# A change to a kernel

A Trainium2 kernel in Tile for eight cores. Each change is traced through the code before it is run; then its result is given, and at the end why.

## The inputs

From the reference program:

~~~python
D_MODEL = 1024
BATCH = 1
SEQ = 512
DEPTH = 4
N_MIXERS = 3
GRID_W = 64
D_FF = -(-8 * D_MODEL // (3 * 256)) * 256
NORM_EPS = 1e-6
NEG_INF = -1e30
QBLK = 128
A_GROUPS = ((128, 1), (512, 4), (2048, 16))
A_NG = len(A_GROUPS)
A_HEAD_DIM = 64
A_HEADS = D_MODEL // A_HEAD_DIM
A_QKV = 3 * A_NG * A_HEADS * A_HEAD_DIM
B_HEAD_DIM = 128
B_HEADS = D_MODEL // B_HEAD_DIM
B_KV_HEADS = 2
B_ROPE_THETA = 10000.0
B_QKV = (B_HEADS + 2 * B_KV_HEADS) * B_HEAD_DIM
C_HEADS = 16
C_Q_LORA = 384
C_KV_LORA = 256
C_NOPE = 64
C_ROPE = 32
C_V = 64
C_ROPE_THETA = 10000.0
C_IN = C_Q_LORA + C_KV_LORA + C_ROPE
N_A = (DEPTH + 2) // 3
N_B = (DEPTH + 1) // 3
N_C = DEPTH // 3
kernel_name = 'hybrid_dilated_axial_mla_encoder'
_drawn_inputs = setup_float32
def setup_float32(seed: int = 0) -> dict:
    key = jax.random.key(0)
    ks = jax.random.split(key, 20)
    f32 = jnp.float32
    def w(k, shape, fan_in):
        return jax.random.normal(k, shape, f32) * (fan_in ** -0.5)
    def g(k, shape):
        return 1.0 + 0.05 * jax.random.normal(k, shape, f32)
    return {
        'x': jax.random.normal(ks[0], (BATCH, SEQ, D_MODEL), f32),
        'norm_mix_pre': g(ks[1], (DEPTH, D_MODEL)),
        'norm_mix_post': g(ks[2], (DEPTH, D_MODEL)),
        'norm_ffn_pre': g(ks[3], (DEPTH, D_MODEL)),
        'norm_ffn_post': g(ks[4], (DEPTH, D_MODEL)),
        'ffn_wg': w(ks[5], (DEPTH, D_MODEL, D_FF), D_MODEL),
        'ffn_wu': w(ks[6], (DEPTH, D_MODEL, D_FF), D_MODEL),
        'ffn_wd': w(ks[7], (DEPTH, D_FF, D_MODEL), D_FF),
        'a_wqkv': w(ks[8], (N_A, D_MODEL, A_QKV), D_MODEL),
        'a_wo': w(ks[9], (N_A, A_HEADS * A_HEAD_DIM, D_MODEL), A_HEADS * A_HEAD_DIM),
        'b_wqkv': w(ks[10], (N_B, D_MODEL, B_QKV), D_MODEL),
        'b_qnorm': g(ks[11], (N_B, B_HEAD_DIM)),
        'b_knorm': g(ks[12], (N_B, B_HEAD_DIM)),
        'b_wo': w(ks[13], (N_B, B_HEADS * B_HEAD_DIM, D_MODEL), B_HEADS * B_HEAD_DIM),
        'c_win': w(ks[14], (N_C, D_MODEL, C_IN), D_MODEL),
        'c_qnorm': g(ks[15], (N_C, C_Q_LORA)),
        'c_kvnorm': g(ks[16], (N_C, C_KV_LORA)),
        'c_wuq': w(ks[17], (N_C, C_Q_LORA, C_HEADS * (C_NOPE + C_ROPE)), C_Q_LORA),
        'c_wukv': w(ks[18], (N_C, C_KV_LORA, C_HEADS * (C_NOPE + C_V)), C_KV_LORA),
        'c_wo': w(ks[19], (N_C, C_HEADS * C_V, D_MODEL), C_HEADS * C_V),
    }
def setup_float32(seed=0):
    import zlib
    import numpy as np
    out = dict(_drawn_inputs(seed))
    spreads = {}
    factors = {'b_knorm': 2.848, 'c_qnorm': 8.0}
    for name, (base, spread) in spreads.items():
        noise = np.random.default_rng([zlib.crc32(name.encode()), seed]).standard_normal(out[name].shape)
        drawn = base * np.exp(spread * noise) if base else spread * noise
        out[name] = __import__('jax').numpy.asarray(drawn.astype(out[name].dtype))
    for name, factor in factors.items():
        out[name] = (out[name] * factor).astype(out[name].dtype)
    return out
def setup_inputs():
    return {k: jnp.asarray(v).astype(jnp.bfloat16) for k, v in setup_float32(0).items()}
~~~

## The kernel

This version passes the check below. Parts that the changes do not touch are left out, as marked.

~~~python
import numpy as np
import ml_dtypes
import concourse.bass as bass
from concourse import mybir
BF = mybir.dt.bfloat16
H = mybir.dt.float16
F32 = mybir.dt.float32
I32 = mybir.dt.int32
ACT = mybir.ActivationFunctionType
ALU = mybir.AluOpType
AX = mybir.AxisListType
GROUPS = [list(range(8))]
EPS = 1e-6
DEPTH = 4
FF = 352
def input_shard_spec():
    ax = ("core_a", "core_b", "hbm")
    return {
        "x": (None, ax, None),
        "ffn_wg": (None, None, ax),
        "ffn_wu": (None, None, ax),
        "ffn_wd": (None, ax, None),
        "c_wuq": (None, None, ax),
        "c_wukv": (None, None, ax),
    }
def _bf(a):
    return np.ascontiguousarray(np.asarray(a, dtype=np.float32)).astype(ml_dtypes.bfloat16)
def _hf(a):
    return np.ascontiguousarray(np.asarray(a, dtype=np.float32)).astype(np.float16)
def _pos_tokens():
    p = np.arange(512)
    s, rr, R, i = p // 256, (p // 128) % 2, (p // 16) % 8, p % 16
    return 64 * R + 4 * i + 2 * s + rr
NEG = -60000.0
def _tables():
# ... lines 36 to 58 left out
    for a, pp in enumerate((pos // 64, pos % 64)):
        ang = pp[:, None] * fr[None, :]
        for pr in range(2):
            sli = slice(a * 64 + pr * 32, a * 64 + pr * 32 + 32)
            bc[:, sli] = np.cos(ang)
            bs[:, sli] = np.sin(ang) * (-1 if pr == 0 else 1)
    bc = bc.reshape(4, 128, 128).transpose(1, 0, 2)
    bs = bs.reshape(4, 128, 128).transpose(1, 0, 2)
# ... lines 67 to 77 left out
    return dict(dist=_bf(dist), slopes=slopes, bc=_hf(bc), bs=_hf(bs), cq=_hf(cq), ck=ck,
                ident=_bf(np.eye(128)), identh=_hf(np.eye(128)))
def kernel(tc, ins, outs):
    nc = tc.nc
    T = _tables()
    dr = {k: nc.inline_tensor(v, name="tab_" + k) for k, v in T.items()}
    pid = nc.sync.partition_id()
    with (
        tc.sbuf_pool(name="const", bufs=1) as cp,
        tc.sbuf_pool(name="wts", bufs=1) as wp,
        tc.sbuf_pool(name="work", bufs=2) as kp,
        tc.psum_pool(name="ps", bufs=2) as pp,
        tc.manual_schedule(engines={mybir.EngineType.PE, mybir.EngineType.Activation,
                                    mybir.EngineType.DVE, mybir.EngineType.SP}),
    ):
        V, S, PE = nc.vector, nc.scalar, nc.tensor
        def bank(name, shape=(128, 512), dt=F32, tag="t"):
            return pp.tile(list(shape), dt, name=name, tag=tag, bufs=2 if tag == "t" else 1)
        def bank2(name, shape=(128, 1024)):
            return pp.tile(list(shape), F32, name=name, tag="s", bufs=2)
        anchor = [None]
        def mm(*a, **k):
            anchor[0] = PE.matmul(*a, **k)
        queue, done, credit = [], set(), [0.0]
        clock, hold, events, tasks = [0.0], [0.0], {}, []
        def post(key, lat):
            events[key] = clock[0] + lat
        def spawn(gen, prio, lat=0.0):
            tasks.append([prio, clock[0] + lat, gen, None])
            tasks.sort(key=lambda x: x[0])
        def keep_warm(us):
            n = int(us * 0.85 / 0.135)
            if n > 0:
                ps = bank("warm", (128, 256))
                for _ in range(n):
                    PE.matmul(ps[:], ones[:], warm[:], start=True, stop=True)
        def drive():
            while tasks:
                best, soon = None, None
                for x in tasks:
                    if x[3] is not None:
                        if x[3] not in events:
                            continue
                        x[1], x[3] = max(x[1], events[x[3]]), None
                    if x[1] <= clock[0]:
                        best = x
                        break
                    soon = x[1] if soon is None else min(soon, x[1])
                if best is None:
                    if any(x[0] == 100 and x[3] is not None for x in tasks):
                        keep_warm(soon - clock[0])
                    clock[0] = soon
                    continue
                try:
                    y = next(best[2])
                except StopIteration:
                    tasks.remove(best)
                    continue
                if isinstance(y, str):
                    best[3] = y
                else:
                    clock[0] += y[0]
                    best[1] = clock[0] + y[1]
                    if best[0] == 100:
                        feed(sum(y))
        def run(entry):
            for d in entry[2]():
                if anchor[0] is not None:
                    tc.add_manual_dep(
                        d.ins, anchor[0].ins.name,
                        mybir.DependencyInfo(mybir.DependencyClass.Sync, mybir.DependencyReason.DATA),
                        reason="pace the loads")
        def feed(us):
            credit[0] = min(credit[0] + us * 0.9, 1.5)
            if clock[0] < hold[0]:
                return
            while queue and credit[0] > 0 and (queue[0][1] is None or queue[0][1] in done):
                e = queue.pop(0)
                credit[0] -= e[3]
                run(e)
        def need(key):
            while any(e[0] == key for e in queue):
                run(queue.pop(0))
        def later(key, after, cost, fn):
            queue.append((key, after, fn, cost))
        W, made = {}, {}
        def wtile(key, shape, tag, bufs=1, dt=BF):
            if key not in W:
                W[key] = wp.tile(list(shape), dt, name=key, tag=tag, bufs=bufs)
            return W[key]
        def q_aqkv(l, after=None):
            src = ins["a_wqkv"][l].rearrange("(f p) (c n) -> p f c n", p=128, n=1024)
            for k in (0, 3, 1, 4, 2, 5, 6, 7, 8):
                def fn(k=k):
                    t = wtile(f"aw{l}", [128, 9, 8, 128], "aw")
                    return [nc.sync.dma_start(out=t[:, k], in_=src[:, :, k, bass.ds(pid * 128, 128)])]
                later(f"aqkv{l}", after, 1.5, fn)
        def q_wo(l, src, after=None):
            v = src.rearrange("(f p) n -> p f n", p=128)
            for k in range(8):
                def fn(k=k):
                    t = wtile(f"wo{l}", [128, 8, 1024], "wo", 2)
                    return [nc.sync.dma_start(out=t[:, k, :], in_=v[:, k, :])]
                later(f"wo{l}", after, 0.8, fn)
        def q_ffn(l, after=None):
# ... lines 183 to 185 left out
                    def fn(k=k, hf=hf, v=v):
                        t = wtile(f"{k}{l}", [128, 8, FF], k, 2)
                        return [nc.sync.dma_start(out=t[:, 4 * hf:4 * hf + 4, :], in_=v[:, 4 * hf:4 * hf + 4, :])]
                    later(f"ffn{l}", after, 1.1, fn)
            for m in range(3):
                def fn(m=m):
                    M = 128 if m < 2 else 96
                    t = wtile(f"wd{l}", [128, 3, 1024], "wd", 2)
                    return [nc.sync.dma_start(out=t[0:M, m, :], in_=ins["ffn_wd"][l, m * 128:m * 128 + M])]
                later(f"ffn{l}", after, 0.8, fn)
        def q_const(key, shape, dt, srcs, cost=0.4, after=None):
            def fn():
                t = W[key] = cp.tile(list(shape), dt, name=key)
                return [nc.sync.dma_start(out=o(t), in_=i) for o, i in srcs]
            later(key, after, cost, fn)
        def full(t):
            return t[:]
        xin = kp.tile([64, 1024], BF, name="xin", tag="dsnd")
        nc.sync.dma_start(out=xin[:], in_=ins["x"][0])
        ident = cp.tile([128, 128], BF, name="ident")
        nc.scalar.dma_start(out=ident[:], in_=dr["ident"][:, :])
        S.preload_act_table_set("natural_log_exp_and_others")
        grows = cp.tile([128, 128], BF, name="grows")
# ... lines 209 to 211 left out
        ones = cp.tile([128, 128], BF, name="ones")
        V.memset(ones[:], 1.0)
        warm = cp.tile([128, 256], BF, name="warm")
        V.memset(warm[:], 1.0)
        epst = cp.tile([128, 1], F32, name="epst")
        V.memset(epst[:], EPS)
        onet = cp.tile([128, 1], F32, name="onet")
        V.memset(onet[:], 1.0)
        csnd = [cp.tile([128, 2, 16, 6], H, name=f"csnd{s}") for s in range(2)]
# ... lines 221 to 223 left out
        for _ in range(2):
            run(queue.pop(0))
        def load_dist():
            W["dist"] = kp.tile([128, 2304], BF, name="dist", tag="rc", bufs=1)
            return [nc.sync.dma_start(out=W["dist"][:], in_=dr["dist"][:, :])]
# ... lines 229 to 236 left out
            def fn(c=c, off=off):
                t = wtile("bcw", [128, 8, 1088], "aw")
                return [nc.sync.dma_start(out=t[:, :, 704 + c * 128:704 + (c + 1) * 128], in_=bsrc[:, :, bass.ds(off, 128)])]
# ... lines 240 to 249 left out
            def fn(k=k):
                t = W["bcw"]
                return [nc.sync.dma_start(out=t[:, 2 * k:2 * k + 2, 0:672], in_=wsrc[:, 2 * k:2 * k + 2, :])]
# ... lines 253 to 265 left out
        h_res = cp.tile([128, 2, 8, 32], F32, name="h_res")
        def coll(out, in_, stream=None, **kw):
            with tc.collective(replica_groups=GROUPS, shared_outs=[out], sems=1, stream=stream) as cc:
                inc = cc.remote_dma_broadcast_einops(out, in_, remote_sem=cc.sems[0], **kw)
                cc.wait_inc(cc.sems[0], inc, acquire=[out])
        def rsqrt(out, ms, n):
            S.activation(out, ms, ACT.Ln, bias=epst[0:out.shape[0], :], scale=1.0 / n)
            S.activation(out, out, ACT.Exp, scale=-0.5)
        def gain(a, l):
            return gains[:, a, l, :].unsqueeze(2).to_broadcast([128, 8, 32])
        def square(src, name):
            sq = kp.tile([128, 8, 32], BF, name=name + "sq", tag="sq")
            S.activation(sq[:], src, ACT.Square)
            return sq
        def mean_r(sq, ms, name):
            for f in range(8):
                mm(ms, ones[:], sq[:, f, :], start=(f == 0), stop=(f == 7))
            r = kp.tile([128, 32], F32, name=name + "r", tag="nr")
            rsqrt(r[:], ms, 1024)
            return r[:].unsqueeze(1).to_broadcast([128, 8, 32])
        def post_norm(ps, s, a, l, ms, name, out=None):
            sq = square(ps, name)
            yg = kp.tile([128, 8, 32], F32, name=name + "yg", tag="yg")
            V.tensor_tensor(yg[:], ps, gain(a, l), ALU.mult)
            yield 0.0, 0.5
            r = mean_r(sq, ms, name)
            V.tensor_tensor(yg[:], yg[:], r, ALU.mult)
            V.tensor_tensor(h_res[:, s] if out is None else out, yg[:], h_res[:, s], ALU.add)
            yield 0.25, 1.3
        def pre_norm(s, a, l, out, ms, name):
            sq = square(h_res[:, s], name)
            hg = kp.tile([128, 8, 32], F32, name=name + "hg", tag="hg")
            V.tensor_tensor(hg[:], h_res[:, s], gain(a, l), ALU.mult)
            hold[0] = max(hold[0], clock[0] + 3.0)
            yield 0.0, 0.5
            r = mean_r(sq, ms, name)
            return V.tensor_tensor(out, hg[:], r, ALU.mult)
        def send_y(s, a, l, yt, ms, name, key):
            snd = kp.tile([128, 2, 128], H, name=name + "snd", tag="snd")
            sent = yield from pre_norm(s, a, l, snd[:].rearrange("p a (i f) -> p f (a i)", f=8), ms, name)
            if key[0:2] == "y0":
                anchor[0] = sent
            coll(yt[:, 2 * s:2 * s + 2].rearrange("p a r i f -> p a r (i f)"), snd[:],
                 repeat="R p a c -> S p a R c", stream=f"s{s}")
            yield 0.25, 0.0
            post(key, 3.5)
            hold[0] = max(hold[0], clock[0] + 1.5)
        def new_yt(name):
            return kp.tile([128, 4, 8, 16, 8], H, name=name, tag="yt")
        def setcols(yt, s, f):
            return yt[:, 2 * s:2 * s + 2, :, :, f].rearrange("p a r i -> p (a r i)")
        def clscols(yt, r, f):
            return yt[:, r, :, :, f].rearrange("p r i -> p (r i)")
        hps = bank("hps")
        for f in range(8):
            mm(hps[:, f * 64:(f + 1) * 64], xin[:, f * 128:(f + 1) * 128],
               ident[0:64, 0:64].rearrange("p (i r) -> p r i", r=4), start=True, stop=True)
        hv = hps[:].rearrange("p (f s i) -> p s f i", f=8, s=2)
        for s in range(2):
            V.tensor_copy(h_res[:, s], hv[:, s])
        gps = bank("gps", (128, 128), BF)
        PE.transpose(gps[:], grows[:], ident[:])
        gains = cp.tile([128, 4, 4, 8], F32, name="gains")
        V.tensor_copy(gains[:], gps[:].rearrange("p (a l f) -> p a l f", a=4, l=4))
        yt = new_yt("yt0")
        for s in range(2):
            spawn(send_y(s, 0, 0, yt, bank(f"m0s{s}", tag="oc"[s])[:, 0:32], f"m0s{s}", f"y0{s}"), s)
        keep_warm(1.0)
        drive()
        keep_warm(3.5)
        def prep_bias():
            need("identh")
            bias = cp.tile([128, 2, 4, 768], H, name="bias")
            dist, slopes = W["dist"], W["slopes"]
            for h in range(2):
                c = h * 3
                V.tensor_scalar(bias[:, h, :, 0:512], dist[:, 0:2048].rearrange("p (r k) -> p r k", r=4),
                                slopes[:, c:c + 1], NEG, op0=ALU.mult, op1=ALU.max)
                for g in (1, 2):
                    V.tensor_scalar(bias[:, h, :, 384 + g * 128:512 + g * 128],
                                    dist[:, 1920 + g * 128:2048 + g * 128].unsqueeze(1).to_broadcast([128, 4, 128]),
                                    slopes[:, c + g:c + g + 1], NEG, op0=ALU.mult, op1=ALU.max)
            return bias
        def expo(src, Wd, scale, mx, nm):
            P = kp.tile([128, Wd], H, name="P" + nm, tag="P", bufs=3)
            sm = kp.tile([128, 2], F32, name="sm" + nm, tag="sm", bufs=4)
            S.activation(P[:], src, ACT.Exp, bias=mx, scale=scale, accum_out=sm[:, 0:1])
            return P, sm
        def soft_plain(sps, Wd, nm):
            mx = kp.tile([128, 1], F32, name="mx" + nm, tag="mx", bufs=4)
            V.tensor_reduce(mx[:], sps[:, 0:Wd], AX.X, ALU.max, negate=True)
            return expo(sps[:, 0:Wd], Wd, 1.0, mx[:], nm)
        def attention(l, nsub, score, soft, pv, nb, us):
            osnd = kp.tile([128, 2, 8, 32], H, name=f"osnd{l}", tag="osnd")
            orcv = kp.tile([128, 2, 8, 32], H, name=f"orcv{l}", tag="orcv")
            y2 = new_yt(f"y2{l}")
            made["y2"] = y2
            units = [(r, h) for r in range(4) for h in range(nsub)]
            n = len(units)
            P, sc, tps, PT, ops = {}, {}, {}, {}, {}
            def scores(k):
                r, h = units[k]
                sc[k] = bank2(f"s{l}{r}{h}")
                score(sc[k], r, h)
            scores(0)
            yield 0.3 * us, 0.0
            for k in range(n + 3):
                if k + 1 < n:
                    scores(k + 1)
                if k < n:
                    r, h = units[k]
                    P[k] = soft(sc.pop(k), r, h, f"{l}{r}{h}")
                    yield 0.25 * us, 0.0
                if 0 <= k - 3 < n:
                    r, h = units[k - 3]
                    s, rr = r // 2, r % 2
                    if rr == 0 and h == 0:
                        ops[s] = bank(f"o{l}{s}", (128, 2, 128), tag="o")
                    pv(ops[s], rr, r, h, PT.pop(k - 3))
                    if rr == 1 and h == nsub - 1:
                        S.copy(osnd[:, s].rearrange("p R (a i) -> p a R i", a=2),
                               ops[s][:].rearrange("p a (R i) -> p a R i", R=8))
                        coll(orcv[:, s], osnd[:, s], rearrange="R p S i -> S p R i", stream=f"s{s}")
                        hold[0] = max(hold[0], clock[0] + 1.5)
                        spawn(chain_o(l, s, orcv, y2), 2 * l, 2.4)
                    yield 0.25 * us, 0.0
                if 0 <= k - 2 < n:
                    PT[k - 2] = kp.tile([128, nb, 128], H, name=f"PT{l}{k}", tag="PT", bufs=3)
                    dst, src = PT[k - 2][:].rearrange("p b q -> p (b q)"), tps.pop(k - 2)
                    if k % 3 == 0 and k < n:
                        V.tensor_copy(dst, src[:])
                    else:
                        S.copy(dst, src[:])
                if 0 <= k - 1 < n:
                    p, sm = P.pop(k - 1)
                    V.reciprocal(sm[:, 1:2], sm[:, 0:1])
                    V.tensor_scalar(p[:], p[:], sm[:, 1:2], None, op0=ALU.mult)
                    tp = tps[k - 1] = bank(f"tp{l}{k}", (128, nb * 128), H)
                    for b in range(nb):
                        anchor[0] = PE.transpose(tp[:, b * 128:(b + 1) * 128], p[:, b * 128:(b + 1) * 128],
                                                 W["identh"][:])
                    yield 0.25 * us, 0.25 * us
        def chain_o(l, s, orcv, y2):
            yield f"c{4 * l + s - 1}"
            need(f"wo{l}")
            wo = W[f"wo{l}"]
            ps = bank(f"y{l}{s}", tag="c")
            yps = ps[:, 0:256].rearrange("p (f i) -> p f i", f=8)
            for f in range(8):
                for R in range(8):
                    mm(yps[:, f, :], wo[:, R, f * 128:(f + 1) * 128], orcv[:, s, R, :], start=(R == 0), stop=(R == 7))
                if f % 2 and f < 7:
                    yield 0.45, 0.0
            if s:
                done.add(f"wo{l}")
            yield from post_norm(yps, s, 1, l, ps[:, 256:288], f"pm{l}{s}")
            yield from send_y(s, 2, l, y2, ps[:, 288:320], f"f{l}{s}", f"f{l}{s}")
            post(f"c{4 * l + s}", 0.0)
        def chain_f(l, s, rc, yt):
            n = 4 * l + 2 + s
            yield f"c{n - 1}"
            ps = bank(f"rs{l}{s}", tag="c")
            for R in range(8):
                mm(ps[:, 0:256], W["identh"][:], rc[:, s, R, :], start=(R == 0), stop=(R == 7))
            fps = ps[:, 0:256].rearrange("p (f i) -> p f i", f=8)
            yield 1.1, 0.0
            if l == 3:
                yield from finish_out(s, fps, ps)
                return
            yield from post_norm(fps, s, 3, l, ps[:, 256:288], f"pf{l}{s}")
            if l == 1:
                yown = kp.tile([128, 8, 32], H, name="yown", tag="yown")
                yield from pre_norm(s, 0, 2, yown[:], ps[:, 288:320], f"m2s{s}")
                yield 0.25, 1.0
                yield from latents(s, yown, yt)
            else:
                yield from send_y(s, 0, l + 1, yt, ps[:, 288:320], f"m{l + 1}s{s}", f"y{l + 1}{s}")
            post(f"c{n}", 0.0)
        def finish_out(s, fps, ps):
            hb = kp.tile([128, 8, 32], BF, name="hb", tag="yown")
            yield from post_norm(fps, s, 3, 3, ps[:, 256:288], f"pf3{s}", out=hb[:])
            ops = bank(f"out{s}", (32, 1024), BF, tag="o")
            for f in range(8):
                PE.transpose(ops[:, f * 128:(f + 1) * 128], hb[:, f, :], ident[:])
            osb = kp.tile([32, 1024], BF, name="osb", tag="dsnd")
            S.copy(osb[:, 0:384], ops[:, 0:384])
            V.tensor_copy(osb[:, 384:1024], ops[:, 384:1024])
            oall = wp.tile([32, 8, 1024], BF, name=f"oall{s}", tag="wo", bufs=2)
            coll(oall[:], osb[:], repeat="R p f -> S p R f", stream=f"s{s}")
            dst = outs[0][0].rearrange("(R i s r) f -> s r i R f", R=8, i=16, s=2, r=2)
            for rr in range(2):
                nc.sync.dma_start(out=dst[s, rr], in_=oall[rr * 16:(rr + 1) * 16])
            post(f"c{14 + s}", 0.0)
            yield 0.3, 0.0
        def mixer_a(l, yt):
            need(f"aqkv{l // 3}")
            li = l // 3
            qT = [kp.tile([128, 512], H, name=f"qT{g}", tag=f"qT{g}", bufs=1) for g in range(3)]
            kT = [kp.tile([128, 512], H, name=f"kT{g}", tag=f"kT{g}", bufs=1) for g in range(3)]
            va = kp.tile([128, 4, 384], H, name="va", tag="va", bufs=1)
            aw = W[f"aw{li}"]
            for s in range(2):
                yield f"y{l}{s}"
                for g in range(3):
                    ps = bank2("qkps")
                    for c in range(2):
                        for f in range(8):
                            if f == 4:
                                yield 0.53, 0.0
                            mm(ps[:, c * 512:c * 512 + 256], aw[:, c * 3 + g, f, :], setcols(yt, s, f),
                               start=(f == 0), stop=(f == 7))
                        yield 0.53, 0.0
                    S.mul(qT[g][:, s * 256:(s + 1) * 256], ps[:, 0:256], 0.125)
                    V.tensor_copy(kT[g][:, s * 256:(s + 1) * 256], ps[:, 512:768])
                    if l == 0 and (s, g) == (1, 0):
                        made["bias"] = prep_bias()
                for rr in range(2):
                    r = 2 * s + rr
                    ps = bank("vps", (128, 384))
                    for f in range(8):
                        if f == 4:
                            yield 0.8, 0.0
                        mm(ps[:].rearrange("p (g n) -> p g n", g=3), clscols(yt, r, f), aw[:, 6:9, f, :],
                           start=(f == 0), stop=(f == 7))
                    if rr:
                        S.copy(va[:, r, :], ps[:])
                    else:
                        V.tensor_copy(va[:, r, :], ps[:])
                    yield 0.8, 0.0
            done.add(f"a{li}")
            bias = made["bias"]
            def score(sps, r, h):
                hs = slice(h * 64, h * 64 + 64)
                rs_ = slice(r * 128, (r + 1) * 128)
                mm(sps[:, 0:512], qT[0][hs, rs_], kT[0][hs, :], start=True, stop=True)
                for g in (1, 2):
                    mm(sps[:, 384 + g * 128:512 + g * 128], qT[g][hs, rs_], kT[g][hs, rs_], start=True, stop=True)
            def soft(sps, r, h, nm):
                mx = kp.tile([128, 1], F32, name="mx" + nm, tag="mx", bufs=4)
                sx = kp.tile([128, 768], F32, name="sx" + nm, tag="sx", bufs=2)
                V.tensor_tensor_reduce(sx[:], sps[:, 0:768], bias[:, h, r], -1.0, 3.0e38, ALU.add, ALU.min, mx[:])
                return expo(sx[:], 768, -1.0, mx[:], nm)
            def pv(ops, rr, r, h, PT):
                o = ops[h * 64:h * 64 + 64, rr, :]
                for b in range(6):
                    g, kb = (0, b) if b < 4 else (b - 3, r)
                    mm(o, va[:, kb, g * 128 + h * 64:g * 128 + h * 64 + 64], PT[:, b, :], start=(b == 0), stop=(b == 5))
            yield from attention(l, 2, score, soft, pv, 6, 1.45)
        def prep_b():
            need("bgain")
            bct, bst, bgain = W["bct"], W["bst"], W["bgain"]
            Ct = cp.tile([128, 4, 2, 128], H, name="Ct")
            St = cp.tile([128, 4, 2, 128], H, name="St")
            for c in range(2):
                V.tensor_tensor(Ct[:, :, c, :], bct[:], bgain[:, c, :].unsqueeze(1).to_broadcast([128, 4, 128]), ALU.mult)
                for pr in range(2):
                    sv = St[:, :, c, :].rearrange("p t (a r f) -> p t a r f", a=2, r=2)[:, :, :, pr, :]
                    bv = bst[:].rearrange("p t (a r f) -> p t a r f", a=2, r=2)[:, :, :, pr, :]
                    gv = bgain[:, c, :].rearrange("p (a r f) -> p a r f", a=2, r=2)[:, :, 1 - pr, :]
                    for a in range(2):
                        V.tensor_tensor(sv[:, :, a], bv[:, :, a], gv[:, a].unsqueeze(1).to_broadcast([128, 4, 32]), ALU.mult)
            return Ct, St
        def mixer_b(l, yt):
            Ct, St = made["b"]
            need("wb")
            wb = W["bcw"]
            qT = kp.tile([128, 512], H, name="bqT", tag="qT0", bufs=1)
            kT = kp.tile([128, 512], H, name="bkT", tag="kT0", bufs=1)
            v = kp.tile([128, 4, 128], H, name="bv", tag="v0", bufs=1)
            for s in range(2):
                yield f"y{l}{s}"
                ss = kp.tile([128, 2, 2], F32, name="bss", tag="bss")
                qr = kp.tile([128, 2, 256], H, name="bqr", tag="bqr")
                for a in range(2):
                    n = 2 * s + a
                    ps = bank2(f"bq{n}")
                    for f in range(8):
                        mm(ps[:, 0:384], clscols(yt, n, f), wb[:, f, 704:1088], start=(f == 0), stop=(f == 7))
                    yield 1.6, 0.0
                    junk = kp.tile([128, 128], BF, name="junk", tag="junk")
                    for c in range(2):
                        S.activation(junk[:], ps[:, c * 128:(c + 1) * 128], ACT.Square, accum_out=ss[:, a, c:c + 1])
                    S.copy(v[:, n, :], ps[:, 256:384])
                    t1 = kp.tile([128, 256], F32, name="bt1", tag="bt1")
                    t2 = kp.tile([128, 256], F32, name="bt2", tag="bt2")
                    V.tensor_tensor(t1[:], ps[:, 0:256], Ct[:, n].rearrange("p c d -> p (c d)"), ALU.mult)
                    pv_ = ps[:, 0:256].rearrange("p (a r f) -> p a r f", a=4, r=2)
                    sv = St[:, n].rearrange("p c (a r f) -> p (c a) r f", a=2, r=2)
                    tv = t2[:].rearrange("p (a r f) -> p a r f", a=4, r=2)
                    for pr in range(2):
                        V.tensor_tensor(tv[:, :, pr, :], pv_[:, :, 1 - pr, :], sv[:, :, pr, :], ALU.mult)
                    V.tensor_tensor(qr[:, a, :], t1[:], t2[:], ALU.add)
                ssf = ss[:].rearrange("p a c -> p (a c)")
                rsqrt(ssf, ssf, 128)
                yield 0.0, 1.8
                dg = kp.tile([128, 2, 2, 128], H, name="bdg", tag="bdg")
                tp = bank(f"bt{s}", (128, 2, 2, 128))
                for a in range(2):
                    for c in range(2):
                        V.tensor_scalar(dg[:, c, a, :], W["identh"][:], ss[:, a, c:c + 1], 128 ** -0.5 if c == 0 else 1.0,
                                        op0=ALU.mult, op1=ALU.mult)
                        mm(tp[:, c, a, :], qr[:, a, c * 128:(c + 1) * 128], dg[:, c, a, :], start=True, stop=True)
                S.copy(qT[:, s * 256:(s + 1) * 256], tp[:, 0].rearrange("p a q -> p (a q)"))
                S.copy(kT[:, s * 256:(s + 1) * 256], tp[:, 1].rearrange("p a q -> p (a q)"))
            def score(sps, r, h):
                mm(sps[:, 0:512], qT[:, r * 128:(r + 1) * 128], kT[:], start=True, stop=True)
            def pv(ops, rr, r, h, PT):
                for b in range(4):
                    mm(ops[:, rr, :], v[:, b, :], PT[:, b, :], start=(b == 0), stop=(b == 3))
            yield from attention(l, 1, score, lambda sps, r, h, nm: soft_plain(sps, 512, nm), pv, 4, 1.1)
        def prep_c():
            need("cqt")
            win, wuq, wukv, crows = W["bcw"], W["wuq"], W["wukv"], W["crows"]
            wrope = cp.tile([128, 3, 128], BF, name="wrope")
            wnope = cp.tile([128, 3, 128], BF, name="wnope")
            wkn = cp.tile([128, 2, 128], BF, name="wkn")
            V.tensor_copy(win[:, :, 672:688], win[:, :, 656:672])
            V.tensor_copy(win[:, :, 688:704], win[:, :, 640:656])
            for h in range(2):
# ... lines 585 to 588 left out
                V.tensor_copy(wrope[:, :, 64 + h * 32 + 16:64 + h * 32 + 32], wuq[:, :, h * 96 + 64:h * 96 + 80])
            cgps = bank("cgps", (128, 5), BF)
            PE.transpose(cgps[:], crows[:], ident[0:5, 0:5])
            cgain = cp.tile([128, 5], F32, name="cgain")
            V.tensor_copy(cgain[:], cgps[:])
            return wrope, wnope, wkn, cgain
        def latents(s, yown, lat):
            win, ckt, cgain = W["bcw"], W["ckt"], made["c"][3]
            ps = bank(f"cl{s}", tag="o")
            lp = ps[:, 0:192].rearrange("p (m i) -> p m i", m=6)
            for m in (5, 0, 1, 2, 3, 4):
                M = 128 if m < 5 else 64
                for f in range(8):
                    mm(lp[0:M, m, :], win[:, f, m * 128:m * 128 + M], yown[:, f, :], start=(f == 0), stop=(f == 7))
                if m % 2:
                    yield 0.45, 0.0
            out = csnd[s][:].rearrange("p a i f -> p f (a i)")
            k1 = kp.tile([32, 2, 32], F32, name="ck1", tag="ck1")
            V.tensor_tensor(k1[:, 0, :], lp[0:32, 5, :], ckt[0:32, s * 32:(s + 1) * 32], ALU.mult)
            V.tensor_tensor(k1[:, 1, :], lp[32:64, 5, :], ckt[32:64, s * 32:(s + 1) * 32], ALU.mult)
            V.tensor_tensor(out[0:32, 5, :], k1[:, 0, :], k1[:, 1, :], ALU.add)
            sq = kp.tile([128, 5, 32], BF, name="csq", tag="csq")
            S.activation(sq[:], lp[:, 0:5, :], ACT.Square)
            hold[0] = max(hold[0], clock[0] + 3.0)
            yield 0.0, 0.6
            r = kp.tile([128, 2, 32], F32, name="cr", tag="cr")
            for k, (a, b) in enumerate(((0, 3), (3, 5))):
                ms = ps[:, 192 + k * 32:224 + k * 32]
                for f in range(a, b):
                    mm(ms, ones[:], sq[:, f, :], start=(f == a), stop=(f == b - 1))
                S.activation(r[:, k, :], ms, ACT.Ln, bias=epst[:], scale=1.0 / (384 if k == 0 else 256))
            S.activation(r[:], r[:], ACT.Exp, scale=-0.5)
            lg = kp.tile([128, 5, 32], F32, name="clg", tag="clg")
            V.tensor_tensor(lg[:], lp[:, 0:5, :], cgain[:].unsqueeze(2).to_broadcast([128, 5, 32]), ALU.mult)
            for k, (a, b) in enumerate(((0, 3), (3, 5))):
                V.tensor_tensor(out[:, a:b, :], lg[:, a:b, :], r[:, k, :].unsqueeze(1).to_broadcast([128, b - a, 32]), ALU.mult)
            coll(lat[:, 2 * s:2 * s + 2].rearrange("p a r i f -> p a r (i f)"),
                 csnd[s][:].rearrange("p a i f -> p a (i f)"),
                 repeat="R p a c -> S p a R c", stream=f"s{s}")
            yield 0.3, 0.0
            post(f"y2{s}", 3.2)
            hold[0] = max(hold[0], clock[0] + 1.5)
            if s:
                done.add("c")
        def mixer_c(l, lat):
            wrope, wnope, wkn, cgain = made["c"]
            wukv, cqt = W["wukv"], W["cqt"]
            qh = [kp.tile([96, 512], H, name=f"cq{h}", tag=f"qT{h}", bufs=1) for h in range(2)]
            kh = [kp.tile([96, 512], H, name=f"ckk{h}", tag=f"kT{h}", bufs=1) for h in range(2)]
            v = kp.tile([128, 4, 128], H, name="cv", tag="v0", bufs=1)
            sc = 96 ** -0.5
            for s in range(2):
                yield f"y{l}{s}"
                ss = slice(s * 256, (s + 1) * 256)
                def lv(f):
                    return lat[:, 2 * s:2 * s + 2, :, :, f].rearrange("p a r i -> p (a r i)")
                p1 = bank2(f"cp1{s}")
                for f in range(3):
                    mm(p1[:, 0:256], wnope[:, f, :], lv(f), start=(f == 0), stop=(f == 2))
# ... lines 648 to 659 left out
                t1 = kp.tile([64, 2, 256], F32, name="cr1", tag="cr1", bufs=1)
# ... lines 661 to 668 left out
            def score(sps, r, h):
                mm(sps[:, 0:512], qh[h][:, r * 128:(r + 1) * 128], kh[h][:], start=True, stop=True)
            def pv(ops, rr, r, h, PT):
                for b in range(4):
                    mm(ops[h * 64:h * 64 + 64, rr, :], v[:, b, h * 64:h * 64 + 64], PT[:, b, :],
                       start=(b == 0), stop=(b == 3))
            yield from attention(l, 2, score, lambda sps, r, h, nm: soft_plain(sps, 512, nm), pv, 4, 1.2)
        def ffn_set(l, s, y2, rc, yt):
# ... lines 677 to 679 left out
            act = kp.tile([128, 3, 256], H, name=f"act{l}{s}", tag="act")
            prev = []
            def product():
                if prev:
                    m, M, sg = prev.pop()
                    V.tensor_tensor(act[0:M, m, :], sg[0:M, 0, :], sg[0:M, 1, :], ALU.mult)
            for m in range(3):
                M = 128 if m < 2 else 96
                gps, ups = bank(f"fg{l}{s}{m}", (128, 256)), bank2(f"fu{l}{s}{m}")
                g, e = (kp.tile([128, 256], F32, name=n, tag=n) for n in ("fg", "fe"))
                sg = kp.tile([128, 2, 256], H, name="fs", tag="fs")
# ... lines 691 to 706 left out
            dsnd = kp.tile([128, 8, 8, 32], H, name=f"dsnd{l}{s}", tag="dsnd")
            outs_ = {}
            def part(f, m):
                M = 128 if m < 2 else 96
                mm(outs_[f], wd[0:M, m, f * 128:(f + 1) * 128], act[0:M, m, :], start=(m == 0), stop=(m == 2))
            def evac(f, n, src, eng):
                o = dsnd[:, :, f:f + n, :].rearrange("p R f i -> p f R i")
                i_ = src.rearrange("p f (R i) -> p f R i", R=8)
                if eng:
                    V.tensor_copy(o, i_)
                else:
                    S.copy(o, i_)
# ... lines 719 to 753 left out
        def main():
            yt = made["yt"]
            for l in range(DEPTH):
                yield from (mixer_a if l in (0, 3) else mixer_b if l == 1 else mixer_c)(l, yt)
                y2 = made["y2"]
                rc = kp.tile([128, 2, 8, 256], H, name=f"rc{l}", tag="rc", bufs=1)
                if l == 1:
                    yt = kp.tile([128, 4, 8, 16, 6], H, name="lat", tag="yt")
# ... lines 762 to 775 left out
~~~

## The check

Each version is built for the chip and then run in the instruction-level simulator with its race detector on. The run must end, and the outputs must be finite and agree with the reference within bounds. A version can fail by a data race, a semaphore race, a deadlock, NaN or inf, wrong values, a read of memory that it has not written, or a refusal by the build. The simulator fills memory that was never written with NaN and refuses most reads of bytes that still belong to an earlier tile. Tile gives a tile its slot at its first write; tiles of one tag take their slots in the order in which the code first writes them, while other ready work may be reordered; a deadlock over slots is found when the kernel is built.

## Change 1, to the kernel above

~~~diff
--- before.py
+++ after.py
@@ -137,7 +137,10 @@
                     best[3] = y
                 else:
                     clock[0] += y[0]
-                    best[1] = clock[0] + y[1]
+                    lat = y[1]
+                    if best[0] < 100 and lat > 0 and not any(x[0] == 100 and x[3] is not None for x in tasks):
+                        lat = lat * 1.3 + 0.4
+                    best[1] = clock[0] + lat
                     if best[0] == 100:
                         feed(sum(y))
         def run(entry):
@@ -367,7 +370,12 @@
                 r, h = units[k]
                 sc[k] = bank2(f"s{l}{r}{h}")
                 score(sc[k], r, h)
+            ops[0] = bank(f"o{l}0", (128, 512), tag="o")
+            def spin(s, n):
+                for _ in range(n):
+                    PE.matmul(ops[s][:, 256:512], ones[:], warm[:], start=True, stop=True)
             scores(0)
+            spin(0, 6)
             yield 0.3 * us, 0.0
             for k in range(n + 3):
                 if k + 1 < n:
@@ -375,16 +383,18 @@
                 if k < n:
                     r, h = units[k]
                     P[k] = soft(sc.pop(k), r, h, f"{l}{r}{h}")
+                    if k < 3:
+                        spin(0, (8, 7, 4)[k])
                     yield 0.25 * us, 0.0
                 if 0 <= k - 3 < n:
                     r, h = units[k - 3]
                     s, rr = r // 2, r % 2
-                    if rr == 0 and h == 0:
-                        ops[s] = bank(f"o{l}{s}", (128, 2, 128), tag="o")
-                    pv(ops[s], rr, r, h, PT.pop(k - 3))
+                    if s and rr == 0 and h == 0:
+                        ops[s] = bank(f"o{l}{s}", (128, 512), tag="o")
+                    pv(ops[s][:, 0:256].rearrange("p (a q) -> p a q", a=2), rr, r, h, PT.pop(k - 3))
                     if rr == 1 and h == nsub - 1:
                         S.copy(osnd[:, s].rearrange("p R (a i) -> p a R i", a=2),
-                               ops[s][:].rearrange("p a (R i) -> p a R i", R=8))
+                               ops[s][:, 0:256].rearrange("p (a R i) -> p a R i", a=2, R=8))
                         coll(orcv[:, s], osnd[:, s], rearrange="R p S i -> S p R i", stream=f"s{s}")
                         hold[0] = max(hold[0], clock[0] + 1.5)
                         spawn(chain_o(l, s, orcv, y2), 2 * l, 2.4)
@@ -464,34 +474,44 @@
             kT = [kp.tile([128, 512], H, name=f"kT{g}", tag=f"kT{g}", bufs=1) for g in range(3)]
             va = kp.tile([128, 4, 384], H, name="va", tag="va", bufs=1)
             aw = W[f"aw{li}"]
-            for s in range(2):
-                yield f"y{l}{s}"
+            def qk(s, g):
+                ps = bank2("qkps")
+                for c in range(2):
+                    for f in range(8):
+                        mm(ps[:, c * 512:c * 512 + 256], aw[:, c * 3 + g, f, :], setcols(yt, s, f),
+                           start=(f == 0), stop=(f == 7))
+                        if f in (3, 7):
+                            yield 0.53, 0.0
+                S.mul(qT[g][:, s * 256:(s + 1) * 256], ps[:, 0:256], 0.125)
+                V.tensor_copy(kT[g][:, s * 256:(s + 1) * 256], ps[:, 512:768])
+            def vals(r, eng):
+                ps = bank("vps", (128, 384))
+                for f in range(8):
+                    if f == 4:
+                        yield 0.8, 0.0
+                    mm(ps[:].rearrange("p (g n) -> p g n", g=3), clscols(yt, r, f), aw[:, 6:9, f, :],
+                       start=(f == 0), stop=(f == 7))
+                if eng:
+                    S.copy(va[:, r, :], ps[:])
+                else:
+                    V.tensor_copy(va[:, r, :], ps[:])
+                yield 0.8, 0.0
+            if l == 0:
                 for g in range(3):
-                    ps = bank2("qkps")
-                    for c in range(2):
-                        for f in range(8):
-                            if f == 4:
-                                yield 0.53, 0.0
-                            mm(ps[:, c * 512:c * 512 + 256], aw[:, c * 3 + g, f, :], setcols(yt, s, f),
-                               start=(f == 0), stop=(f == 7))
-                        yield 0.53, 0.0
-                    S.mul(qT[g][:, s * 256:(s + 1) * 256], ps[:, 0:256], 0.125)
-                    V.tensor_copy(kT[g][:, s * 256:(s + 1) * 256], ps[:, 512:768])
-                    if l == 0 and (s, g) == (1, 0):
+                    for s in range(2):
+                        yield f"y{l}{s}"
+                        yield from qk(s, g)
+                for r in range(4):
+                    yield from vals(r, r > 0)
+                    if r == 1:
                         made["bias"] = prep_bias()
-                for rr in range(2):
-                    r = 2 * s + rr
-                    ps = bank("vps", (128, 384))
-                    for f in range(8):
-                        if f == 4:
-                            yield 0.8, 0.0
-                        mm(ps[:].rearrange("p (g n) -> p g n", g=3), clscols(yt, r, f), aw[:, 6:9, f, :],
-                           start=(f == 0), stop=(f == 7))
-                    if rr:
-                        S.copy(va[:, r, :], ps[:])
-                    else:
-                        V.tensor_copy(va[:, r, :], ps[:])
-                    yield 0.8, 0.0
+            else:
+                for s in range(2):
+                    yield f"y{l}{s}"
+                    for g in range(3):
+                        yield from qk(s, g)
+                    for rr in range(2):
+                        yield from vals(2 * s + rr, rr)
             done.add(f"a{li}")
             bias = made["bias"]
             def score(sps, r, h):
@@ -532,41 +552,50 @@
             qT = kp.tile([128, 512], H, name="bqT", tag="qT0", bufs=1)
             kT = kp.tile([128, 512], H, name="bkT", tag="kT0", bufs=1)
             v = kp.tile([128, 4, 128], H, name="bv", tag="v0", bufs=1)
-            for s in range(2):
-                yield f"y{l}{s}"
-                ss = kp.tile([128, 2, 2], F32, name="bss", tag="bss")
-                qr = kp.tile([128, 2, 256], H, name="bqr", tag="bqr")
-                for a in range(2):
-                    n = 2 * s + a
-                    ps = bank2(f"bq{n}")
-                    for f in range(8):
-                        mm(ps[:, 0:384], clscols(yt, n, f), wb[:, f, 704:1088], start=(f == 0), stop=(f == 7))
-                    yield 1.6, 0.0
-                    junk = kp.tile([128, 128], BF, name="junk", tag="junk")
-                    for c in range(2):
-                        S.activation(junk[:], ps[:, c * 128:(c + 1) * 128], ACT.Square, accum_out=ss[:, a, c:c + 1])
-                    S.copy(v[:, n, :], ps[:, 256:384])
-                    t1 = kp.tile([128, 256], F32, name="bt1", tag="bt1")
-                    t2 = kp.tile([128, 256], F32, name="bt2", tag="bt2")
-                    V.tensor_tensor(t1[:], ps[:, 0:256], Ct[:, n].rearrange("p c d -> p (c d)"), ALU.mult)
-                    pv_ = ps[:, 0:256].rearrange("p (a r f) -> p a r f", a=4, r=2)
-                    sv = St[:, n].rearrange("p c (a r f) -> p (c a) r f", a=2, r=2)
-                    tv = t2[:].rearrange("p (a r f) -> p a r f", a=4, r=2)
-                    for pr in range(2):
-                        V.tensor_tensor(tv[:, :, pr, :], pv_[:, :, 1 - pr, :], sv[:, :, pr, :], ALU.mult)
-                    V.tensor_tensor(qr[:, a, :], t1[:], t2[:], ALU.add)
-                ssf = ss[:].rearrange("p a c -> p (a c)")
-                rsqrt(ssf, ssf, 128)
-                yield 0.0, 1.8
-                dg = kp.tile([128, 2, 2, 128], H, name="bdg", tag="bdg")
-                tp = bank(f"bt{s}", (128, 2, 2, 128))
-                for a in range(2):
-                    for c in range(2):
-                        V.tensor_scalar(dg[:, c, a, :], W["identh"][:], ss[:, a, c:c + 1], 128 ** -0.5 if c == 0 else 1.0,
-                                        op0=ALU.mult, op1=ALU.mult)
-                        mm(tp[:, c, a, :], qr[:, a, c * 128:(c + 1) * 128], dg[:, c, a, :], start=True, stop=True)
-                S.copy(qT[:, s * 256:(s + 1) * 256], tp[:, 0].rearrange("p a q -> p (a q)"))
-                S.copy(kT[:, s * 256:(s + 1) * 256], tp[:, 1].rearrange("p a q -> p (a q)"))
+            def tile_in(n):
+                ps = bank2(f"bq{n}")
+                for f in range(8):
+                    mm(ps[:, 0:384], clscols(yt, n, f), wb[:, f, 704:1088], start=(f == 0), stop=(f == 7))
+                    if f == 3:
+                        yield 0.8, 0.0
+                junk = kp.tile([128, 128], BF, name="junk", tag="junk")
+                ss = kp.tile([128, 2], F32, name="bss", tag="bss", bufs=3)
+                qr = kp.tile([128, 256], H, name="bqr", tag="bqr", bufs=3)
+                for c in range(2):
+                    S.activation(junk[:], ps[:, c * 128:(c + 1) * 128], ACT.Square, accum_out=ss[:, c:c + 1])
+                rsqrt(ss[:], ss[:], 128)
+                t1 = kp.tile([128, 256], F32, name="bt1", tag="bt1")
+                t2 = kp.tile([128, 256], F32, name="bt2", tag="bt2")
+                V.tensor_tensor(t1[:], ps[:, 0:256], Ct[:, n].rearrange("p c d -> p (c d)"), ALU.mult)
+                pv_ = ps[:, 0:256].rearrange("p (a r f) -> p a r f", a=4, r=2)
+                sv = St[:, n].rearrange("p c (a r f) -> p (c a) r f", a=2, r=2)
+                tv = t2[:].rearrange("p (a r f) -> p a r f", a=4, r=2)
+                for pr in range(2):
+                    V.tensor_tensor(tv[:, :, pr, :], pv_[:, :, 1 - pr, :], sv[:, :, pr, :], ALU.mult)
+                V.tensor_tensor(qr[:], t1[:], t2[:], ALU.add)
+                S.copy(v[:, n, :], ps[:, 256:384])
+                yield 0.8, 0.0
+                pend.append((n, ss, qr))
+            def finish():
+                n, ss, qr = pend.pop(0)
+                dg = kp.tile([128, 2, 128], H, name="bdg", tag="bdg")
+                tp = bank(f"bt{n}", (128, 2, 128))
+                for c in range(2):
+                    V.tensor_scalar(dg[:, c, :], W["identh"][:], ss[:, c:c + 1], 128 ** -0.5 if c == 0 else 1.0,
+                                    op0=ALU.mult, op1=ALU.mult)
+                    mm(tp[:, c, :], qr[:, c * 128:(c + 1) * 128], dg[:, c, :], start=True, stop=True)
+                S.copy(qT[:, n * 128:(n + 1) * 128], tp[:, 0, :])
+                S.copy(kT[:, n * 128:(n + 1) * 128], tp[:, 1, :])
+            pend = []
+            for n in range(4):
+                if n % 2 == 0:
+                    yield f"y{l}{n // 2}"
+                yield from tile_in(n)
+                if n != 1:
+                    while len(pend) > 1:
+                        finish()
+            yield 0.0, 1.2
+            finish()
             def score(sps, r, h):
                 mm(sps[:, 0:512], qT[:, r * 128:(r + 1) * 128], kT[:], start=True, stop=True)
             def pv(ops, rr, r, h, PT):
~~~

### Trace

1. Hunks in order.
 - `drive`: stretches `y[1]` for tasks of priority below 100 when main is not parked on an event. Touches only `best[1]`, so emission order.
 - `attention` head: `ops[0]` is created early as `(128, 512)` F32, tag "o" (bufs 1); `spin` writes columns 256:512 of it.
 - `attention` body: `spin(0, (8, 7, 4)[k])` for k<3; `ops[1]` alone is created in the loop; `pv` and `S.copy` use columns 0:256.
 - `mixer_a`: generators `qk` and `vals`. For l=0 the order is g outer, s inner, then four `vals`, with `prep_bias` after r=1. For l=3 the order is as before.
 - `mixer_b`: per-tile `tile_in(n)` and a delayed `finish()`. Tags bss and bqr (bufs 3), bdg, and PSUM tags "s" and "t".

2. `drive`. `lat = lat * 1.3 + 0.4` changes when a task is next eligible. Could it emit a consumer before its producer? Main's reads of `yt`, `lat` and `y2` are gated by string events, and `post(key, ...)` stands after the producing instructions in each generator. `x[3] not in events` skips the task until then, whatever `lat` is. Chains that share PSUM tag "c" are serialised by `yield f"c{4 * l + s - 1}"` and `yield f"c{n - 1}"`, and `post(f"c...")` follows the last use of `ps`. So two tiles of bufs-1 tag "c" cannot interleave in emission.

3. In the first `drive()` the tasks are two `send_y` with priorities 0 and 1. No main is parked, so 0.5 becomes 1.05 for both. Their tiles sq, hg, nr and snd have two buffers each, and `ms` lies in "o" for s=0 and "c" for s=1. Both can be live at once. Every core runs the same Python, so the collectives have the same order everywhere, and each stream keeps its own order s0 or s1.

4. `attention`, tag "o". `ops[0]` gets its slot at the first `spin`, after `scores(0)`. Which tile held "o" before, and are all its accessors already emitted?
 - l=0: the holder is m0s0. Its `mean_r` comes before `post("y00")`, and `mixer_a` waits for y00.
 - l=1: o01, last read by `S.copy` in layer 0.
 - l=2: cl1 from `latents`. Its PSUM reads (`k1`, `sq`, `lg`, the two Ln) stand before `post(f"y2{s}")`, and `mixer_c` yields y21 before `attention`.
 - l=3: o21, read in layer 2.
 In each case the release depends only on instructions already emitted. The earlier first write therefore does not make PE wait on something behind it in its queue.

5. Can another task want "o" while `ops[0]` is live? During attention the spawned chains are `chain_o`, whose PSUM is `tag="c"`. `latents` and `finish_out` come from `chain_f`, after that layer's FFN. `cl0` could overlap `ffn_set(1, 1)`, whose tail is left out, but that pairing involves no tile the diff moves. `ops[1]` is first written at r=2, h=0. For nsub=2 that is unit 4, k=7; `S.copy` of `ops[0]` was emitted at unit 3, k=6. For nsub=1 it is unit 2, k=5, against a copy at k=4. The slot is free in order.

6. PSUM accumulation in that bank. 512 F32 is 2048 bytes, exactly one bank. The Trainium skill's PSUM page says a `first_mm` clears the written bits of the whole bank in the quadrants touched. Can a spin clear bits in the middle of a `pv` group? Spins occur at start and at k=0,1,2; `pv` starts at k=3 under `0 <= k - 3`. The TensorE page says matmuls start and complete in program order. So every spin precedes every `pv`. Each `pv` group opens with `start=(b == 0)` and runs to its stop inside one call without a yield. The spin columns 256:512 are never read.

7. Spin operands: `ones` [128,128] and `warm` [128,256], BF, both memset near the top; output [128,256] F32. These are the operands of `keep_warm`. The view `"p (a q) -> p a q"` with a=2 gives q=128, so `ops[h*64:h*64+64, rr, :]` is 64 by 128 as before. `"p (a R i) -> p a R i"` with a=2, R=8 gives i=16, matching osnd's `(a i)`=32. `spin` calls `PE.matmul` rather than `mm`, so `anchor` stays on a score or transpose.

8. `mixer_a`, l=0. Trips: (g0,s0), (g0,s1), (g1,s0), up to (g2,s1). A repeated `yield "y00"` finds the key still in `events`, which is never deleted. `qk` fills columns s*256 of qT[g] and kT[g]; six trips cover all three tiles. The weights `c*3+g` are 0,3 then 1,4 then 2,5, all issued by the end of `need("aqkv0")`. Yields inside `qk` hold one "s" tile of two; `vals` holds one "t" tile of two. `vals` for r=0..3 covers `va`. All this precedes `done.add("a0")`, so entries gated on "a0" for the "aw" slot still follow the last read of `aw0`.

9. `prep_bias` moved from (s=1, g=0) to after `vals(1)`. Is anything of its inputs overwritten by then? `dist` has tag "rc", bufs 1; the next holder `rc0` is created after `mixer_a` in `main`. `need("identh")` pops the same queue prefix. Those loads may be paced on a later `anchor` matmul, but that matmul is already emitted and needs no later load. `made["bias"]` is set before `bias = made["bias"]`. For l=3 it persists, from pool `cp`.

10. Can the later reads of yt0's first half be hit by a peer's write to that slot? Tag "yt" has two buffers: yt0, y20, then yt1 in yt0's slot. A sender of yt1 needs FFN results built on every core's attention output. Each core sends that only after its `vals`, since `pv` reads `va` and `score` reads qT. The reads come before any such write.

11. `mixer_b` by hand. n=0: pend=[0], no finish. n=1: skipped, pend=[0,1]. n=2: pend=[0,1,2], finish 0 and 1, pend=[2]. n=3: pend=[2,3], finish 2. After `yield 0.0, 1.2`, finish 3. Tiles bss and bqr: n=2 takes the third buffer while 0 and 1 are pending; n=3 takes buffer 0 after `finish` emitted its readers. With two buffers n=2 would have stuck; `bufs=3` closes it. bdg and t1/t2 have two buffers, consumed within one call.

12. Does `finish` write all it must? qT and kT columns n*128 for n=0,1,2,3, matching `r*128` in `score`. Originally a in set s landed at s*256+a*128, the same. `tp[:, c, :]` is 128 columns per c; c=1's start clears bits but not data, and c=0 is already complete. `ss[:, c:c+1]` is written by `accum_out`, then by `rsqrt` with n=128, then used as an F32 scalar; c=0 carries 128**-0.5. Each product and sum is as before. `pend` is bound before the first `tile_in` runs.

13. `ps` in `tile_in` is held over the f=3 yield in one of two "s" slots; the printed chains do not take "s". At the y11 wait main holds no PSUM tile, so `keep_warm` can take "t". DVE ops in `tile_in` read at most one PSUM operand each. SBUF shrinks: bqr goes from 2x1024 to 3x512 bytes, bdg from 2x1024 to 2x512.

14. Weighing. The riskiest new access is the spin into the early `ops[0]`, in a bufs-1 bank that `latents` also uses and that later holds `pv` sums. It is closed by `post(f"y2{s}")` standing after all reads of `cl1`, and by `pv` starting only at `0 <= k - 3`. The residue is in the unprinted parts of `ffn_set` and `main`, under the altered emission times. The forecast is that the version passes.

Verdict before the run: it passes the check (chance of passing: 88 in 100).

### Result

The version passed the check.

## Why change 1 passed

A near version deadlocked:

~~~text
concourse.bass_interp.DeadlockException: Deadlock detected!
Tile bss_1383 (needed by I-1385, InstActivation from kernel.py::565) is waiting for a slot of tag 'bss' (without tag= or offset=, a tile's tag is its name) of pool 'work' (bufs=2); all of that tag's slots are held by bss_1271, bss_1309.
If the tiles on a line above must be live at the same time, raise bufs= for their tag or give some of them another tag.
Core 0, ins I-1386, InstActivation from kernel.py::565 deadlocked waiting for instruction I-1385, InstActivation from kernel.py::565 to complete in instruction I-1386
[cut]
~~~

From that version to this one:

~~~diff
--- before.py
+++ after.py
@@ -560,6 +560,6 @@
                         yield 0.8, 0.0
                 junk = kp.tile([128, 128], BF, name="junk", tag="junk")
-                ss = kp.tile([128, 2], F32, name="bss", tag="bss")
-                qr = kp.tile([128, 256], H, name="bqr", tag="bqr")
+                ss = kp.tile([128, 2], F32, name="bss", tag="bss", bufs=3)
+                qr = kp.tile([128, 256], H, name="bqr", tag="bqr", bufs=3)
                 for c in range(2):
                     S.activation(junk[:], ps[:, c * 128:(c + 1) * 128], ACT.Square, accum_out=ss[:, c:c + 1])
~~~

The version holds because every tile can get its slot. The riskiest place is the delayed `finish()` in `mixer_b`. For n=1 the test `if n != 1` skips the drain, so `tile_in(2)` runs while `pend` still holds tiles 0 and 1. At that point three `ss` tiles and three `qr` tiles are live.

The line that keeps it right is `tag="bss", bufs=3`, with the same count on `bqr`. The two are the only lines that differ from the near version, which left both at the pool's `bufs=2`. Its message says that `bss_1383` waits while all slots are held by `bss_1271` and `bss_1309`. By the code these are the tiles of n=2, n=0 and n=1.

The last readers of the `ss` tiles 0 and 1 are the `V.tensor_scalar` calls in `finish()`, written after all of `tile_in(2)`. The Square activation of n=2 therefore needs a release that comes only from later code. VectorE reaches that code only after its own n=2 reads of the same `ps` bank, and Tile orders those reads behind the activation. `bqr` likely closes a second cycle: its n=2 write stands in front of those `V.tensor_scalar` calls on VectorE, while its old readers are the matmuls that need `dg`. No run shows `bqr` alone.

With three slots, n=3 reuses the slot of n=0, whose readers were emitted by the drain after n=2. The deciding rule is Tile's: a tile takes its slot at its first write, and under `manual_schedule` a first write that needs a slot which only later code in the fixed engine order frees deadlocks the build when that code is itself held behind that write. The message agrees with it: the third tile waits on the first two.

On a chip. No chip run of this version is shown, and a pass in the simulator leaves that open.

The trace in hindsight. Step 11 decided it: it ran `pend` by hand to [0,1,2], said "With two buffers n=2 would have stuck", and the near version's message shows exactly that. Step 14 ranked the early `ops[0]` bank as riskier than this slot count; the pass raises no objection to either. Steps 4, 5, 10 and 14 leaned on the left-out `ffn_set` and `main`; the doubts there about tag "o" and emission times, and about peer writes to the reused "yt" slot, are settled for the simulator only.

To carry over. When a change delays a tile's readers behind the producer of a later tile, count the tiles of that tag live at the worst trip, the skipped drain included, and compare with `bufs`, for every tag passed along.
